# Two-layer diffusion transformer with HGRN and gated-convolution mixers and MLPs

A Trainium2 kernel in Tile, and a series of changes to it. Each change is traced through the code, then its result is given.

The kernel keeps the residual stream transposed in `xT` and runs an HGRN mixer, an MLP, a gated convolution mixer and a second MLP, then a final norm. Each large product splits weights and activations into high and low float32r parts and adds three matmul chains into one PSUM bank. Most weights stream by DMA into `rawp`, are split on ScalarE with VectorE or GpSimd, and wait in `wa` or `wb` until the matmuls have read them. The last column blocks of a projection run in two 256-column halves, so that the norm of one half can overlap other products. Data dependencies and slot releases are tracked automatically, and NOSYNC edges only steer the schedule.

## The inputs

The reference program's inputs, by name, type and shape:

~~~text
x: float32 [1, 512, 1024]
c: float32 [1, 1024]
ctx: float32 [1, 256, 1024]
c_ctx: float32 [1024]
ada_w: float32 [2, 1024, 6144]
ada_b: float32 [2, 6144]
norm1: float32 [2, 1024]
norm2: float32 [2, 1024]
norm_f: float32 [1024]
mlp_w1: float32 [2, 1024, 4096]
mlp_w2: float32 [2, 4096, 1024]
hgrn_w_in: float32 [1, 1024, 5120]
hgrn_lb: float32 [2, 1, 1024]
hgrn_gnorm: float32 [1, 1024]
hgrn_w_out: float32 [1, 1024, 1024]
conv_w_in: float32 [1, 1024, 3072]
conv_w: float32 [1, 3, 1024]
conv_b: float32 [1, 1024]
conv_w_out: float32 [1, 1024, 1024]
~~~

## The kernel

This version passes the check below. Parts that the changes do not touch are left out, as marked.

~~~python
from contextlib import ExitStack
import concourse.bass as bass
import concourse.tile as tile
from concourse import mybir
from concourse.masks import make_identity
from concourse._compat import with_exitstack
F32 = mybir.dt.float32
F32R = mybir.dt.float32r
U8 = mybir.dt.uint8
AF = mybir.ActivationFunctionType
ALU = mybir.AluOpType
PSUM = bass.MemoryType.PSUM
DRAM = bass.MemoryType.DRAM
NOSYNC = mybir.DependencyInfo(mybir.DependencyClass.NoSync, mybir.DependencyReason.DATA)
P = 128
D = 1024
KT = D // P
KH = KT // 2
SEQ = 512
CTX = 256
DFF = 4096
GRID_W = 64
EPS = 1e-6
HEADS = 8
CB = 256
QS = 2.0 ** -60
HALVES = ((0, 256), (256, 512))
FULL = ((0, 512),)
LOGEXP = "natural_log_exp_and_others"
@with_exitstack
def dit_kernel(ctx, tc, x, c, ctx_in, c_ctx, ada_w, ada_b, norm1, norm2, norm_f, mlp_w1, mlp_w2,
               hgrn_w_in, hgrn_lb, hgrn_gnorm, hgrn_w_out, conv_w_in, conv_w, conv_b, conv_w_out, out):
    nc = tc.nc
    const = ctx.enter_context(tc.tile_pool(name="const", bufs=1))
    act = ctx.enter_context(tc.tile_pool(name="act", bufs=KT))
    tmp = ctx.enter_context(tc.tile_pool(name="tmp", bufs=2))
    rawp = ctx.enter_context(tc.tile_pool(name="rawp", bufs=4))
    dram = ctx.enter_context(tc.tile_pool(name="dram", bufs=4, space=DRAM))
    ps_mm = ctx.enter_context(tc.tile_pool(name="ps_mm", bufs=4, space=PSUM))
    ps_st = ExitStack()
    ps_g = ps_st.enter_context(tc.tile_pool(name="ps_g", bufs=2, space=PSUM))
    ps_a = ps_st.enter_context(tc.tile_pool(name="ps_a", bufs=2, space=PSUM))
    hgs = ExitStack()
    was = ExitStack()
    wpool = [was.enter_context(tc.tile_pool(name="wa", bufs=3, side="right"))]
    hcp = hgs.enter_context(tc.tile_pool(name="hcp", bufs=KT))
    sts = ExitStack()
    st = sts.enter_context(tc.tile_pool(name="st", bufs=1))
    def mm_tile(name):
        return ps_mm.tile([P, 512], F32, tag="mm", name=name)
    def a_tile(name):
        return ps_a.tile([P, 512], F32, tag="a", name=name)
    def g_tile(name):
        return ps_g.tile([P, 512], F32, tag="g", name=name)
    def sm_tile(name):
        return ps_sm.tile([P, 512], F32, tag="sm", name=name)
    class Tables:
        def __init__(self):
            self.prev, self.cur = [], []
        def add(self, ins):
            for p in self.prev:
                tc.add_manual_dep(ins.ins, p.ins.name, NOSYNC, reason="table order")
            self.cur.append(ins)
        def switch(self, table=None):
            if self.cur:
                self.prev, self.cur = self.cur, []
            if table is not None:
                self.add(nc.scalar.preload_act_table_set(table))
                self.prev, self.cur = self.cur, []
    tables = Tables()
    weight_dma = [None]
    def dma_w(dst, src):
        ins = nc.sync.dma_start(dst, src)
        if weight_dma[0] is not None:
            tc.add_manual_dep(ins.ins, weight_dma[0].ins.name, NOSYNC, reason="load order")
        return ins
    def dma_next(dst, src):
        weight_dma[0] = dma_w(dst, src)
    def act_fn(*a, **k):
        ins = nc.scalar.activation(*a, **k)
        tables.add(ins)
        return ins
    NT, NCT = SEQ // P, CTX // P
    rowsA = st.tile([P, P], F32, name="rowsA")
    rowsB = st.tile([P, P], F32, name="rowsB")
# ... lines 86 to 90 left out
    c_raw = st.tile([P, 2, KT], F32, name="c_raw")
    dma_next(c_raw[:, 0, :], c.rearrange("o (p j) -> p (o j)", j=KT))
    dma_next(c_raw[:, 1, :], c_ctx.rearrange("(p j) -> p j", j=KT))
    def ada_chunk(k):
        halves = []
        for h in range(2):
            t = st.tile([P, KH, CB], F32, tag="raw0", name=f"adaw{k}_{h}", bufs=5)
            for v in range(2):
                dma_next(t[:, :, v * P:(v + 1) * P], ada_w[0][:, v * D + k * P:v * D + (k + 1) * P]
                         .rearrange("(p j) c -> p j c", j=KT)[:, h * KH:(h + 1) * KH, :])
            halves.append(t)
        return halves
    ada_raw, ada_parts, ada_ps = {0: ada_chunk(0)}, {}, {}
    xt = [st.tile([P, D], F32, tag="xt", name=f"xt{t}", bufs=4) for t in range(NT)]
    for t in range(NT):
        dma_next(xt[t], x[0, t * P:(t + 1) * P, :])
    VA = {}
# ... lines 108 to 120 left out
    ident = const.tile([P, P], F32, name="ident")
    make_identity(nc, ident)
    ones = const.tile([P, P], F32, name="ones")
    nc.gpsimd.memset(ones, 1.0)
    one1 = ones[:, 0:1]
    one_r = const.tile([P, 1], F32R, name="one_r")
    nc.vector.tensor_copy(one_r, one1)
    sel = const.tile([4, 2], F32, name="sel")
    nc.vector.tensor_tensor(out=sel, in0=ident[0:4, 0:2], in1=ident[0:4, 2:4], op=ALU.add)
    eps_t = const.tile([P, 1], F32, name="eps_t")
    nc.gpsimd.memset(eps_t, EPS)
    mz = const.tile([P, SEQ + 1], F32, name="mz")
# ... lines 133 to 137 left out
    for d in range(2):
        mf = st.tile([P, P], F32, name=f"mf{d}")
# ... lines 140 to 143 left out
        mu = const.tile([P, 4, P], U8, name=f"mu{d}")
# ... lines 145 to 147 left out
    for i in range(2):
        t = const.tile([P, 4, P], F32, name=f"scm{i}")
        nc.gpsimd.memset(t, 0.0)
        scm.append(t)
    cs = const.tile([P, KT, 2], F32, name="cs")
    cs_r = st.tile([P, KT, 4], F32R, name="cs_r")
# ... lines 154 to 159 left out
    xT = [const.tile([P, SEQ], F32, name=f"xT{k}") for k in range(KT)]
    pins = {}
    def pin(*names):
        for a, b in zip(names, names[1:]):
            tc.add_manual_dep(pins[b].ins, pins[a].ins.name, NOSYNC, reason="order")
    def rsqrt(v, w, name, n, pool=None):
        if pool is None:
            y0 = tmp.tile([P, 512], F32, tag="y0", name=f"y0_{name}", bufs=2)[:, 0:w]
            t0 = tmp.tile([P, 512], F32, tag="nt", name=f"nt_{name}", bufs=3)[:, 0:w]
        else:
            y0 = pool.tile([P, w], F32, tag="ry", name=f"y0_{name}", bufs=2)
            t0 = pool.tile([P, w], F32, tag="rt", name=f"nt_{name}", bufs=2)
        act_fn(y0, v, AF.Ln, bias=eps_t, scale=1.0 / n)
        pins["exp"] = act_fn(y0, y0, AF.Exp, scale=-0.5)
        nc.vector.tensor_scalar(out=t0, in0=v, scalar1=-0.5 / n, scalar2=-0.5 * EPS, op0=ALU.mult, op1=ALU.add)
        nc.vector.tensor_tensor(out=t0, in0=t0, in1=y0, op=ALU.mult)
        nc.vector.tensor_tensor(out=t0, in0=t0, in1=y0, op=ALU.mult)
        pins["y0"] = nc.vector.scalar_tensor_tensor(out=y0, in0=t0, scalar=1.5, in1=y0, op0=ALU.add, op1=ALU.mult)
        return y0
    def split(t, c0, c1, shift, hi, lo, eng=nc.vector):
        if shift is None:
            nc.scalar.copy(hi[:, c0:c1], t)
            eng.tensor_tensor(out=lo[:, c0:c1], in0=t, in1=hi[:, c0:c1], op=ALU.subtract)
        else:
            i0 = nc.scalar.activation(hi[:, c0:c1], t, AF.Identity, bias=shift)
            i1 = nc.vector.scalar_tensor_tensor(out=lo[:, c0:c1], in0=t, scalar=shift, in1=hi[:, c0:c1],
                                           op0=ALU.add, op1=ALU.subtract)
            return i0, i1
    def h_pair(name, pool=None):
        pool = act if pool is None else pool
        return (pool.tile([P, SEQ], F32R, tag="h_hi", name=f"{name}_hi"),
                pool.tile([P, SEQ], F32R, tag="h_lo", name=f"{name}_lo"))
    ss = st.tile([P, NT + NCT], F32, name="ss")
    def rstd_rows(tiles, o):
        for i, t in enumerate(tiles):
            sq = st.tile([P, D], F32, tag="sqst", name="sqst", bufs=1)
            nc.scalar.activation(sq, t, AF.Square, accum_out=ss[:, o + i:o + i + 1])
        n = len(tiles)
        r = rsqrt(ss[:, o:o + n], n, f"st{o}", D, st)
        ps = a_tile(f"rb{o}")
        for i in range(n):
            nc.tensor.matmul(ps[:, i * P:(i + 1) * P], lhsT=r[:, i:i + 1].broadcast_to([P, P]), rhs=ident,
                             start=True, stop=True)
        rb = st.tile([P, n * P], F32, name=f"rb{o}")
        pins["rb"] = nc.scalar.copy(rb, ps[:, 0:n * P])
        return rb
    n_first = [0]
    def split_first(raw, name):
        hi = st.tile([P, KH, CB], F32R, tag="s_hi", name=f"hi_{name}", bufs=3)
        lo = st.tile([P, KH, CB], F32R, tag="s_lo", name=f"lo_{name}", bufs=3)
        i0 = nc.scalar.copy(hi, raw)
        n_first[0] += 1
        eng = nc.gpsimd if n_first[0] == 2 else nc.vector
        i1 = eng.tensor_tensor(out=lo, in0=raw, in1=hi, op=ALU.subtract)
        pins[name + "_hi"], pins[name + "_lo"] = i0, i1
        return hi, lo
    def first_parts(k):
        raws = ada_raw.get(k) or ada_chunk(k)
        with tc.high_priority():
            ada_parts[k] = [part for h in range(2) for part in split_first(raws[h], f"adst{k}_{h}")]
    def first_rows(k):
        ps = ada_ps[k] = a_tile(f"adst{k}")
        parts = ada_parts.pop(k)
        for i, part in enumerate(parts):
            for j in range(KH):
                nc.tensor.matmul(ps[0:4, 0:CB], lhsT=cs_r[:, i // 2 * KH + j, :], rhs=part[:, j, :],
                                 start=(i + j == 0), stop=(i == len(parts) - 1 and j == KH - 1))
    def transposed(ps, k, tiles):
        for i, t in enumerate(tiles):
            nc.tensor.transpose(ps[:, i * P:(i + 1) * P], t[:, k * P:(k + 1) * P], ident)
        return ps[:, 0:len(tiles) * P]
    colsA = const.tile([P, P], F32, name="colsA")
    colsB = const.tile([P, P], F32, name="colsB")
    vps = a_tile("vps")
    nc.tensor.transpose(vps[:, 0:nb + KT], rowsB[0:nb + KT, :], ident[0:nb + KT, 0:nb + KT])
    nc.vector.tensor_copy(colsB[:, 0:nb + KT], vps[:, 0:nb + KT])
    cols1 = colsB[:, nb:nb + KT]
# ... lines 237 to 240 left out
    for k in range(KT):
        ps = transposed(g_tile("tr") if k in (4, 5) else mm_tile("tr"), k, xt)
        pins[f"xT{k}"] = (nc.scalar.copy if k % 2 == 0 else nc.vector.tensor_copy)(xT[k], ps)
    def vecA(nm, i=0, n=KT):
        o = VA[nm] + i * KT
        return colsA[:, o:o + n]
    def split_half(raw, name, early=False, eng=nc.vector):
        with tc.high_priority():
            hi, lo = [st.tile([P, KH, CB], F32R, tag="xt", name=f"{n}_{name}", bufs=4) if early else
                      wpool[0].tile([P, KH, CB], F32R, tag=n, name=f"{n}_{name}") for n in ("whi", "wlo")]
            pins[name] = nc.scalar.copy(hi, raw)
            eng.tensor_tensor(out=lo, in0=raw, in1=hi, op=ALU.subtract)
        return hi, lo
    def load_half(name, *srcs, **kw):
        raw = rawp.tile([P, KH, CB], F32, tag="raw", name=f"raw_{name}")
        w = CB // len(srcs)
        for i, src in enumerate(srcs):
            dma_next(raw[:, :, i * w:(i + 1) * w], src.rearrange("(k p) c -> p k c", p=P))
        return split_half(raw, name, **kw)
    def load_block(name, *srcs, **kw):
        return [load_half(f"{name}_{h}", *(s[h * KH * P:(h + 1) * KH * P, :] for s in srcs), **kw) for h in range(2)]
    def mm_part(ps, w, ms, rhs, ks, c0, c1, first, last):
        whi, wlo = w
        for k in ks:
            kk = k % KH
            nc.tensor.matmul(ps, lhsT=whi[:, kk, ms], rhs=rhs[k][0][:, c0:c1], start=(k == first), stop=False)
            pins["hi"] = nc.tensor.matmul(ps, lhsT=whi[:, kk, ms], rhs=rhs[k][1][:, c0:c1], start=False, stop=False)
        for k in ks:
            kk = k % KH
            ins = nc.tensor.matmul(ps, lhsT=wlo[:, kk, ms], rhs=rhs[k][0][:, c0:c1], start=False, stop=(k == last))
        return ins
    def mslice(mi):
        return slice(mi * P, (mi + 1) * P)
    def block_products(w, rhs, consume, name, c0, c1, m=0, norm=None, parts=0):
        pss = [mm_tile(f"ps_{name}") for _ in range(2)]
        for h in range(2):
            for mi in range(2):
                ins = mm_part(pss[mi][:, 0:c1 - c0], w[h], mslice(mi), rhs, range(h * KH, (h + 1) * KH), c0, c1,
                              0, KT - 1)
                if norm is not None and 2 * h + mi + 1 == parts:
                    norm(ins)
        for mi in range(2):
            consume(m + mi, pss[mi][:, 0:c1 - c0], c0, c1)
    norms, norms_at = [], [0]
    def later(done, c0, c1):
        norms.append(lambda ins: done(c0, c1, ins))
        norms_at[0] = c1 % SEQ
    def stage(srcs, rhs, consume, name, first=0, last=0, done=None):
        n = len(srcs)
        groups = ([list(range(first))] if first else []) + [[i] for i in range(first, n - last)] + \
            ([list(range(n - last, n))] if last else [])
        for gi, g in enumerate(groups):
            halved = (first > 1 and gi == 0) or (last and gi == len(groups) - 1)
            eng = nc.gpsimd if first and gi < 2 else nc.vector
            ws = [load_block(f"{name}{i}", srcs[i][0], eng=eng) for i in g]
            for (c0, c1) in (HALVES if halved else FULL):
                for w, i in zip(ws, g):
                    norm = norms.pop() if norms and i == g[0] and c0 == norms_at[0] else None
                    block_products(w, rhs, consume, f"{name}{i}", c0, c1, srcs[i][1], norm, 2 if c0 else 3)
                if last and gi == len(groups) - 1 and done is not None:
                    later(done, c0, c1)
            tick(len(g))
    ada_cols = {}
    ada_queue = []
    hold_ada = [True]
    ada_after = [None]
    ada_open = []
    def ada_unit(l, v, j, stt):
        raw = rawp.tile([P, 1, D], F32, tag="araw", name=f"ada_{l}_{v}_{j}", bufs=2)
        dma_w(raw, ada_w[l][:, v * D:(v + 1) * D].rearrange("(p j) c -> p j c", j=KT)[:, j:j + 1, :])
        if j == 0:
            stt["acc"] = tmp.tile([P, D], F32, tag="ada_acc", name=f"acc_{l}_{v}", bufs=1)
        acc = stt["acc"]
        if j == 0:
            ins = nc.vector.tensor_scalar(out=acc, in0=raw[:, 0, :], scalar1=cs[:, 0, 0:1], scalar2=None, op0=ALU.mult)
        else:
            ins = nc.vector.scalar_tensor_tensor(out=acc, in0=raw[:, 0, :], scalar=cs[:, j, 0:1], in1=acc,
                                                 op0=ALU.mult, op1=ALU.add)
        if ada_after[0] is not None:
            tc.add_manual_dep(ins.ins, ada_after[0].ins.name, NOSYNC, reason="order")
        if j == KT // 2:
            ada_finish(ins)
        if j < KT - 1:
            return
        hi = wpool[0].tile([P, KH, CB], F32R, tag="whi", name=f"ahi_{l}_{v}").rearrange("p k c -> p (k c)")
        lo = wpool[0].tile([P, KH, CB], F32R, tag="wlo", name=f"alo_{l}_{v}").rearrange("p k c -> p (k c)")
        nc.scalar.copy(hi, acc)
        nc.vector.tensor_tensor(out=lo, in0=acc, in1=hi, op=ALU.subtract)
        row = rawp.tile([P, 1, D], F32, tag="araw", name=f"row_{l}_{v}", bufs=2)[0:1, 0, :]
        for hf in range(2):
            ps = sm_tile(f"adaps_{l}_{v}_{hf}")
            cc = slice(hf * 512, (hf + 1) * 512)
            nc.tensor.matmul(ps[0:1, :], lhsT=one_r, rhs=hi[:, cc], start=True, stop=False)
            nc.tensor.matmul(ps[0:1, :], lhsT=one_r, rhs=lo[:, cc], start=False, stop=True)
            nc.scalar.copy(row[:, cc], ps[0:1, :])
        scr = dram.tile([1, D], F32, tag="ada_scr", name=f"scr_{l}_{v}")
        nc.gpsimd.dma_start(scr, row)
        col0 = const.tile([P, KT], F32, name=f"adar_{l}_{v}")
        nc.gpsimd.dma_start(col0, scr.rearrange("o (t f) -> f (o t)", f=P))
        ada_open.append((l, v, col0))
    def ada_finish(ins=None):
        while ada_open:
            l, v, col0 = ada_open.pop(0)
            col = const.tile([P, KT], F32, name=f"adac_{l}_{v}")
            first = nc.vector.tensor_tensor(out=col, in0=col0, in1=colsB[:, (l * 6 + v) * KT:(l * 6 + v + 1) * KT],
                                            op=ALU.add)
            if ins is not None:
                tc.add_manual_dep(first.ins, ins.ins.name, NOSYNC, reason="order")
            if v in (1, 4):
                nc.vector.scalar_tensor_tensor(out=col, in0=col, scalar=1.0,
                                               in1=vecA("norm1" if v == 1 else "norm2", l), op0=ALU.add, op1=ALU.mult)
            ada_cols[(l, v)] = col
    def ada_col(l, v):
        if (l, v) not in ada_cols:
            ada_finish()
        return ada_cols[(l, v)]
    def ada_plan(l, vs):
        for v in vs:
            stt = {}
            for j in range(KT):
                ada_queue.append((l, v, j, stt))
    def tick(n=1):
        for _ in range(2 * n):
            if ada_queue and not hold_ada[0]:
                ada_unit(*ada_queue.pop(0))
    h0 = [h_pair(f"h0_{k}") for k in range(KT)]
    hc = [(hcp.tile([P, CTX], F32R, tag="hc_hi", name=f"hc_hi{k}"),
           hcp.tile([P, CTX], F32R, tag="hc_lo", name=f"hc_lo{k}")) for k in range(KT)]
    modc = const.tile([P, 2, KT, 2], F32, name="modc")
    def modulate0(src, r, k, vi, dst):
        n = src.shape[-1]
        t = tmp.tile([P, SEQ], F32, tag="nt", name="mt0", bufs=3)[:, 0:n]
        pins[f"mt{k}"] = nc.vector.scalar_tensor_tensor(out=t, in0=src, scalar=modc[:, 1, k, vi:vi + 1], in1=r,
                                                       op0=ALU.mult, op1=ALU.mult)
        pins[f"hi{k}"], pins[f"lo{k}"] = split(t, 0, n, modc[:, 0, k, vi:vi + 1], *dst)
    def first_vectors(k):
        ps = ada_ps.pop(k)
        rows = st.tile([4, CB], F32, tag="arow", name=f"arow{k}", bufs=2)
        nc.scalar.copy(rows, ps[0:4, 0:CB])
        ps2 = ps[:, CB:]
        for v in range(2):
            nc.tensor.matmul(ps2[:, 2 * v:2 * v + 2], lhsT=rows[:, v * P:(v + 1) * P], rhs=sel, start=True, stop=True)
        dst = modc[:, :, k, :]
        nc.vector.tensor_tensor(out=dst, in0=ps2[:, 0:4].rearrange("p (v q) -> p v q", v=2),
# ... lines 385 to 389 left out
    def wcols(part, hp):
        return W0[:, part * D + hp * CB:part * D + (hp + 1) * CB]
    def fcols(hd):
        return [W0[:, d * D + hd * P:d * D + (hd + 1) * P] for d in range(2)]
    def rows_half(h, *srcs):
        return [s_[h * KH * P:(h + 1) * KH * P, :] for s_ in srcs]
    def context_products(pc, w):
        for d in range(2):
            for h in range(2):
                mm_part(pc[:, d * CTX:(d + 1) * CTX], w[h], mslice(d), hc, range(h * KH, (h + 1) * KH), 0, CTX, 0, KT - 1)
# ... lines 400 to 403 left out
    def other_vectors():
# ... lines 405 to 410 left out
        lb_e = st.tile([P, 16], F32, name="lb_e")
        lb_s = st.tile([P, 16], F32, name="lb_s")
        lb_m = st.tile([P, 16], F32, name="lb_m")
        lb = const.tile([P, 16], F32, name="lb")
        lb1 = const.tile([P, 16], F32, name="lb1")
        lb1n = const.tile([P, 16], F32, name="lb1n")
        lbig = const.tile([P, 16], F32, name="lbig")
# ... lines 418 to 426 left out
        gnq = const.tile([P, KT], F32, name="gnq")
        nc.vector.tensor_scalar(out=gnq, in0=vecA("gnorm"), scalar1=1.0 / QS, scalar2=None, op0=ALU.mult)
        return lb, lb1, lb1n, lbig, gnq
    def first_half(b, h):
        first_w[b].append(load_half(f"{b}0_{h}", *rows_half(h, *first_src[b]), early=(b == "q" and h > 0),
                                    eng=nc.gpsimd if h == 0 else nc.vector))
# ... lines 433 to 436 left out
    for k in range(KT):
# ... lines 438 to 446 left out
        if k == 4:
            xc = [st.tile([P, D], F32, tag="xt", name=f"xc{t}", bufs=4) for t in range(NCT)]
# ... lines 449 to 475 left out
    ps_sm = ctx.enter_context(tc.tile_pool(name="ps_sm", bufs=3, space=PSUM, reuse_waits="tile"))
    ps_o = ctx.enter_context(tc.tile_pool(name="ps_o", bufs=1, space=PSUM, reuse_waits="tile"))
    tables.switch()
    hg = hgs.enter_context(tc.tile_pool(name="hg", bufs=2, reuse_waits="tile"))
    ada_plan(0, (2, 3, 4))
    yT = [hg.tile([P, SEQ], F32, tag="yT", name=f"yT{k}", bufs=HEADS) for k in range(HEADS)]
    def ht(tag, name, w=SEQ, bufs=2):
        return hg.tile([P, w], F32, tag=tag, name=name, bufs=bufs)
    def col(t, d, hd):
        return t[:, d * KT + hd:d * KT + hd + 1]
    def context_sigmoid(z, hd):
        kc = ht("kc", f"kc_{hd}", 2 * CTX, 1)
        act_fn(kc, z, AF.Sigmoid)
        return kc
    def logs(zs, hd):
# ... lines 491 to 494 left out
        R = {}
# ... lines 496 to 568 left out
    def latent_sigmoid(z, d, hd):
        kk = ht("k", f"k_{hd}_{d}", SEQ, 3)
        act_fn(kk, z, AF.Sigmoid)
        zb = ht("de", f"zb_{hd}_{d}", SEQ, 4)
        nc.vector.tensor_scalar(out=zb, in0=z, scalar1=col(lbig, d, hd), scalar2=None, op0=ALU.add)
        return kk, zb
# ... lines 575 to 595 left out
    def scores(o, d, hd):
        ps = sm_tile(f"sc_{hd}_{d}")
        f = d
        for n in range(4):
            s = slice(n * P, (n + 1) * P)
            nc.tensor.matmul(ps[:, s], lhsT=o["kt"][:, s], rhs=o["qt"][:, s], start=True, stop=True)
            nc.tensor.matmul(ps[64 * f:64 * f + 64, n * P + 64 * (1 - f):n * P + 64 * (1 - f) + 64],
                             lhsT=o["kl"][:, n * 64:n * 64 + 64], rhs=o["ql"][:, n * 64:n * 64 + 64],
                             start=True, stop=True)
        nc.vector.copy_predicated(scm[d], pm[d], ps.rearrange("p (n t) -> p n t", t=P))
    def states(o, d, s0, v, name):
# ... lines 607 to 616 left out
        S = {order[0]: s0}
# ... lines 618 to 623 left out
    def recurrence(hd, ops, s0, v):
        S = []
# ... lines 626 to 628 left out
        scs = tmp.tile([P, SEQ], F32, tag="nt", name=f"scs_{hd}", bufs=3)
        nc.vector.tensor_tensor(out=scs.rearrange("p (n t) -> p n t", t=P), in0=scm[0], in1=scm[1], op=ALU.add)
        po = ps_o.tile([P, SEQ], F32, tag="o", name=f"po{hd}")
# ... lines 632 to 636 left out
        osq = tmp.tile([P, SEQ], F32, tag="nt", name=f"osq_{hd}", bufs=3)
        nc.scalar.activation(osq, po, AF.Square, scale=1.0 / QS)
        nc.scalar.copy(yT[hd], po)
        pr = ps_o.tile([P, SEQ], F32, tag="o", name=f"oms_{hd}")
        nc.tensor.matmul(pr, lhsT=ones, rhs=osq, start=True, stop=True)
        return pr
    def readout(hd, pr, gate):
        r = rsqrt(pr, SEQ, f"o{hd}", P)
        y = yT[hd]
        nc.vector.scalar_tensor_tensor(out=y, in0=y, scalar=gnq[:, hd:hd + 1], in1=r, op0=ALU.mult, op1=ALU.mult)
        nc.gpsimd.tensor_tensor(out=y, in0=y, in1=gate, op=ALU.mult)
    def silu_part(part, hp, qg):
        def f(m, ps, c0, c1):
            s = ht("qg", f"qg{part}_{hp}_{m}", SEQ, 4)
            act_fn(s, ps, AF.Sigmoid)
            nc.vector.scalar_tensor_tensor(out=s, in0=s, scalar=QS if part == 3 else 1.0, in1=ps,
                                           op0=ALU.mult, op1=ALU.mult)
            qg[(part, m)] = s
        return f
    def forget_products(hp, mi):
        hd = 2 * hp + mi
        zs = {}
# ... lines 659 to 670 left out
    def value_products(hp):
        wv = load_block(f"v{hp}", wcols(2, hp))
        vl = hg.tile([P, 4, CB], F32, tag="vl", name=f"vl{hp}", bufs=1)
        vc = hg.tile([P, 2, CB], F32, tag="vc", name=f"vc{hp}", bufs=1)
        jobs = [(hc, vc, 0), (hc, vc, 1), (h0, vl, 0), (h0, vl, 1), (h0, vl, 2), (h0, vl, 3)]
        for j0 in (0, 2, 4):
            pss = [mm_tile("psv") for _ in range(2)]
            for h in range(2):
                whi, wlo = wv[h]
                for (src, dst, t), ps in zip(jobs[j0:j0 + 2], pss):
                    tk = slice(t * P, (t + 1) * P)
                    for kk in range(KH):
# ... lines 683 to 685 left out
                        nc.tensor.matmul(ps[:, 0:CB], lhsT=src[k][1][:, tk], rhs=whi[:, kk, :], start=False,
                                         stop=(k == KT - 1))
            for (src, dst, t), ps in zip(jobs[j0:j0 + 2], pss):
                nc.scalar.copy(dst[:, t, :], ps[:, 0:CB])
        return vl, vc
    y2 = []
    def y_split(hd, eng=nc.vector):
        pr = h_pair(f"y_{hd}")
        split(yT[hd], 0, SEQ, None, *pr, eng)
        y2.append(pr)
    late = []
    for hp in range(4):
        hold_ada[0] = hp == 0
        qg = {}
        if hp == 0:
            for part, b in ((3, "q"), (4, "g")):
                for mi in range(2):
                    silu_part(part, 0, qg)(mi, first_ps[(b, mi)], 0, SEQ)
        else:
            block_products(load_block(f"p3_{hp}", wcols(3, hp)), h0, silu_part(3, hp, qg), f"p3_{hp}", 0, SEQ)
            tick()
        zA = forget_products(hp, 0)
        tick()
        tables.switch(LOGEXP)
        A, B = 2 * hp, 2 * hp + 1
# ... lines 711 to 713 left out
        s0 = context_states(kcA, A, vc[:, :, 0:P])
        for f in late:
            f()
        late = []
        tick()
        prA = recurrence(A, oA, s0, vl[:, :, 0:P])
# ... lines 720 to 726 left out
        if hp > 0:
            tables.switch()
            block_products(load_block(f"p4_{hp}", wcols(4, hp)), h0, silu_part(4, hp, qg), f"p4_{hp}", 0, SEQ)
            tick()
            tables.switch(LOGEXP)
# ... lines 732 to 735 left out
        prB = recurrence(B, oB, s0, vl[:, :, P:])
        late = [lambda B=B, prB=prB, g=qg[(4, 1)]: readout(B, prB, g)]
        if hp < 3:
            tables.switch()
    for f in late:
        f()
    tick(len(ada_queue))
    ada_finish()
    for hd in range(KH, HEADS):
        y_split(hd)
    def col_blocks(w, r0=0):
        return [(w[r0:r0 + D, i * CB:(i + 1) * CB], 2 * i) for i in range(D // CB)]
    class Residual:
        def __init__(self, gate, name, norm=True):
            self.gate, self.name, self.norm, self.post = gate, name, norm, None
            if norm:
                self.acc = ssp.tile([P, SEQ], F32, tag="ss_acc", name=f"ss_{name}")
        def __call__(self, m, ps, c0, c1):
            nc.vector.scalar_tensor_tensor(out=xT[m][:, c0:c1], in0=ps, scalar=ada_col(*self.gate)[:, m:m + 1],
                                           in1=xT[m][:, c0:c1], op0=ALU.mult, op1=ALU.add)
            if not self.norm:
                return
            if m == 0:
                nc.scalar.activation(self.acc[:, c0:c1], xT[m][:, c0:c1], AF.Square)
            else:
                sq = tmp.tile([P, SEQ], F32, tag="nt", name=f"sq_{self.name}", bufs=3)
                nc.scalar.activation(sq[:, c0:c1], xT[m][:, c0:c1], AF.Square)
                if self.post is not None and m == KT - 1:
                    self.sq = sq
                else:
                    nc.vector.tensor_tensor(out=self.acc[:, c0:c1], in0=self.acc[:, c0:c1], in1=sq[:, c0:c1], op=ALU.add)
            if self.post is not None:
                self.post(m, c0, c1)
        def rstd(self, c0, c1):
            ps = sm_tile(f"ms_{self.name}")
            pins["ms"] = nc.tensor.matmul(ps[:, 0:c1 - c0], lhsT=ones, rhs=self.acc[:, c0:c1], start=True, stop=True)
            return rsqrt(ps[:, 0:c1 - c0], c1 - c0, self.name, D)
        def modulate(self, l, va, vs, pool=None):
            self.h = []
            def f(c0, c1, ins=None):
                a, sh = ada_col(l, va), ada_col(l, vs)
                with tc.high_priority():
                    r = self.rstd(c0, c1)
                    if ins is not None:
                        tc.add_manual_dep(pins["ms"].ins, ins.ins.name, NOSYNC, reason="order")
                    for k in range(KT):
                        if c0 == 0:
                            self.h.append(h_pair(f"h_{self.name}{k}", pool if k >= KH else None))
                        t = tmp.tile([P, SEQ], F32, tag="nt", name=f"mt_{self.name}", bufs=3)[:, 0:c1 - c0]
                        nc.vector.scalar_tensor_tensor(out=t, in0=xT[k][:, c0:c1], scalar=a[:, k:k + 1], in1=r,
                                                       op0=ALU.mult, op1=ALU.mult)
                        ada_after[0] = split(t, c0, c1, sh[:, k:k + 1], *self.h[k])[1]
            return f
    hgs.close()
    wb = ctx.enter_context(tc.tile_pool(name="wb", bufs=5, reuse_waits="tile"))
    ssp = ctx.enter_context(tc.tile_pool(name="ssp", bufs=1, reuse_waits="tile"))
    hx = ctx.enter_context(tc.tile_pool(name="hx", bufs=KH, reuse_waits="tile"))
    res = Residual((0, 2), "a0h", norm=False)
    for i in range(4):
        w = load_half(f"woa{i}", hgrn_w_out[0][0:KH * P, i * CB:(i + 1) * CB])
        for mi in range(2):
            ps = mm_tile(f"ps_woa{i}")
            pins[f"woa{i}{mi}"] = mm_part(ps, w, mslice(mi), y2, range(KH), 0, SEQ, 0, KH - 1)
            res(2 * i + mi, ps, 0, SEQ)
    pin("woa01", "ctr7")
    res = Residual((0, 2), "a0")
    done = res.modulate(0, 4, 3, hx)
    for g in ((0,), (1,), (2, 3)):
        ws = [load_half(f"wob{i}", hgrn_w_out[0][KH * P:, i * CB:(i + 1) * CB]) for i in g]
        for (c0, c1) in (HALVES if len(g) > 1 else FULL):
            for i, w in zip(g, ws):
                for mi in range(2):
                    ps = mm_tile(f"ps_wob{i}")[:, 0:c1 - c0]
                    ins = mm_part(ps, w, mslice(mi), y2, range(KH, KT), c0, c1, KH, KT - 1)
                    res(2 * i + mi, ps, c0, c1)
                if i == 2 and c0 > 0:
                    done(0, c0, ins)
            if c0 > 0:
                later(done, c0, c1)
    h1 = res.h
    wpool[0] = wb
    was.close()
    up = ctx.enter_context(tc.tile_pool(name="up", bufs=10, reuse_waits="tile"))
    def u_pair(name):
        return (up.tile([P, SEQ], F32R, tag="u_hi", name=f"{name}_hi"), up.tile([P, SEQ], F32R, tag="u_lo", name=f"{name}_lo"))
    def mlp(l, h, then):
        res = None
        for g in range(4):
            u = [u_pair(f"u{l}_{g}_{k}") for k in range(KT)]
            def hidden(m, ps, c0, c1):
                r = up.tile([P, SEQ], F32, tag="mr", name="mr", bufs=3)
                r = r[:, 0:c1 - c0]
                nc.scalar.activation(r, ps, AF.Relu)
                nc.scalar.activation(u[m][0][:, c0:c1], r, AF.Square)
                nc.vector.tensor_tensor(out=r, in0=r, in1=r, op=ALU.mult)
                nc.vector.tensor_tensor(out=u[m][1][:, c0:c1], in0=r, in1=u[m][0][:, c0:c1], op=ALU.subtract)
            stage([(mlp_w1[l][:, g * D + i * CB:g * D + (i + 1) * CB], 2 * i) for i in range(4)], h, hidden,
                  f"w1_{l}_{g}_", 2 if g == 0 else 0, 0)
            last = g == 3
            res = Residual((l, 5), f"m{l}_{g}", norm=last)
            stage(col_blocks(mlp_w2[l], g * D), u, res, f"w2_{l}_{g}_", 0, 2 if last else 0, then(res) if last else None)
        return res
    ada_plan(0, (5,))
    ada_plan(1, (1, 0, 2, 4, 3, 5))
    h2 = mlp(0, h1, lambda res: res.modulate(1, 1, 0)).h
    uc = [u_pair(f"uc_{k}") for k in range(KT)]
    hold = {}
    def conv_consume(which):
        def f(m, ps, c0, c1):
            if which == "c":
                if (m, "c") not in hold:
                    hold[(m, "c")] = hx.tile([P, SEQ], F32, tag="h_hi", name=f"cc{m}")
                nc.scalar.copy(hold[(m, "c")][:, c0:c1], ps)
            elif which == "x":
                cc = hold[(m, "c")]
                nc.vector.tensor_tensor(out=cc[:, c0:c1], in0=cc[:, c0:c1], in1=ps, op=ALU.mult)
                if c1 < SEQ:
                    return
                y = hx.tile([P, SEQ], F32, tag="h_lo", name=f"cy{m}")
                nc.vector.tensor_scalar(out=y, in0=cc, scalar1=vecA("conv_w", 1)[:, m:m + 1],
                                        scalar2=vecA("conv_b")[:, m:m + 1], op0=ALU.mult, op1=ALU.add)
                z3 = cc.rearrange("p (r t) -> p r t", t=GRID_W)
                y3 = y.rearrange("p (r t) -> p r t", t=GRID_W)
                nc.vector.scalar_tensor_tensor(out=y3[:, :, 1:], in0=z3[:, :, :-1], scalar=vecA("conv_w", 0)[:, m:m + 1],
                                               in1=y3[:, :, 1:], op0=ALU.mult, op1=ALU.add)
                nc.vector.scalar_tensor_tensor(out=y3[:, :, :-1], in0=z3[:, :, 1:], scalar=vecA("conv_w", 2)[:, m:m + 1],
                                               in1=y3[:, :, :-1], op0=ALU.mult, op1=ALU.add)
                hold[(m, "y")] = y
            else:
                y = hold[(m, "y")]
                nc.vector.tensor_tensor(out=y[:, c0:c1], in0=y[:, c0:c1], in1=ps, op=ALU.mult)
                split(y[:, c0:c1], c0, c1, None, *uc[m])
        return f
    Wc = conv_w_in[0]
    for fp in range(4):
        blk = lambda part: (Wc[:, part * D + fp * CB:part * D + (fp + 1) * CB], 2 * fp)
        if fp == 0:
            ws = [load_block(f"cvf{p_}", blk(p_)[0], eng=nc.gpsimd) for p_ in (1, 2)]
            for (c0, c1) in HALVES:
                for w, kind in zip(ws, ("c", "x")):
                    norm = norms.pop() if norms else None
                    block_products(w, h2, conv_consume(kind), f"cvf{kind}", c0, c1, 0, norm, 3)
            tick(2)
        else:
            stage([blk(1)], h2, conv_consume("c"), f"cvc{fp}")
            stage([blk(2)], h2, conv_consume("x"), f"cvx{fp}")
        stage([blk(0)], h2, conv_consume("b"), f"cvb{fp}", 1 if fp == 0 else 0)
    tick(len(ada_queue))
    ada_finish()
    res = Residual((1, 2), "a1")
    stage(col_blocks(conv_w_out[0]), uc, res, "cwo", 0, 2, res.modulate(1, 4, 3))
    fin = ctx.enter_context(tc.tile_pool(name="fin", bufs=2, reuse_waits="tile"))
    def final(res):
        xf = [hx.tile([P, SEQ], F32, tag="h_hi" if k % 2 else "h_lo", name=f"xf{k}") for k in range(KT)]
        def scaled(m, c0, c1):
            nc.scalar.activation(xf[m][:, c0:c1], xT[m][:, c0:c1], AF.Copy, scale=vecA("norm_f")[:, m:m + 1])
        res.post = scaled
        def f(c0, c1, ins=None):
            with tc.high_priority():
                pts, rs = {}, {}
                for hf in range(2):
                    for t in range(2):
                        tk = slice(c0 + t * P, c0 + (t + 1) * P)
                        ps = sm_tile(f"pt{hf}") if hf == 0 else mm_tile(f"pt{hf}")
                        for k in range(KH):
                            nc.tensor.transpose(ps[:, k * P:(k + 1) * P], xf[hf * KH + k][:, tk], ident)
                        pts[(t, hf)] = ps
                pr = ps_o.tile([P, SEQ], F32, tag="o", name="msf")
                for t in range(2):
                    for i, part in enumerate((res.acc, res.sq)):
                        nc.tensor.matmul(pr[:, t:t + 1], lhsT=part[:, c0 + t * P:c0 + (t + 1) * P], rhs=one1,
                                         start=(i == 0), stop=(i == 1))
                r = rsqrt(pr[:, 0:2], 2, f"fin{c0}", D, fin)
                for t in range(2):
                    tk = slice(c0 + t * P, c0 + (t + 1) * P)
                    for hf in range(2):
                        ob = act.tile([P, SEQ], F32, tag="h_hi" if hf else "h_lo", name="ob")
                        if hf == 0:
                            nc.vector.tensor_scalar(out=ob, in0=pts[(t, hf)], scalar1=r[:, t:t + 1], scalar2=None, op0=ALU.mult)
                        else:
                            nc.scalar.activation(ob, pts[(t, hf)], AF.Copy, scale=r[:, t:t + 1])
                        nc.sync.dma_start(out[0, tk, hf * SEQ:(hf + 1) * SEQ], ob)
        return f
    mlp(1, res.h, final)
    norms.pop()(None)
_INS = ['x', 'c', 'ctx', 'c_ctx', 'ada_w', 'ada_b', 'norm1', 'norm2', 'norm_f', 'mlp_w1', 'mlp_w2',
        'hgrn_w_in', 'hgrn_lb', 'hgrn_gnorm', 'hgrn_w_out', 'conv_w_in', 'conv_w', 'conv_b', 'conv_w_out']
_OUTS = [((1, 512, 1024), 'float32')]
def kernel(**inputs):
    import numpy as _np
    import concourse.bacc as _bacc
    import concourse.tile as _tile
    from concourse import mybir as _mybir
    from concourse.bass_utils import run_bass_kernel_spmd as _run
    nc = _bacc.Bacc("TRN2", target_bir_lowering=False, num_devices=1)
    arrays, args = {}, []
    for name in _INS:
        a = _np.ascontiguousarray(inputs[name])
        arrays[f"in_{name}_dram"] = a
        args.append(nc.dram_tensor(f"in_{name}_dram", a.shape, _mybir.dt.from_np(a.dtype), kind="ExternalInput").ap())
    for i, (shape, dtype) in enumerate(_OUTS):
        dt = _mybir.dt.from_np(_np.dtype(dtype))
        args.append(nc.dram_tensor(f"out_{i}_dram", shape, dt, kind="ExternalOutput").ap())
    with _tile.TileContext(nc) as tc:
        dit_kernel(tc, *args)
    r = _run(nc, [arrays], core_ids=[0])
    got = tuple(r.results[0][f"out_{i}_dram"] for i in range(len(_OUTS)))
    return got[0]
~~~

## The check

Each version is built for the chip and then run in the instruction-level simulator with its race detector on. The run must end, and the outputs must be finite and agree with the reference within bounds. A version can fail by a data race (a PSUM bank conflict among them), a semaphore race, a deadlock, NaN or inf, wrong values, a read of memory that it has not written, or a refusal by the build. The simulator fills memory that was never written with NaN and refuses most reads of bytes that still belong to an earlier tile. Tile gives a tile its slot at its first write; tiles of one tag take their slots in the order in which the code first writes them, while other ready work may be reordered; a deadlock over slots is found when the kernel is built.

## Change 1, to the kernel above

~~~diff
--- before.py
+++ after.py
@@ -264,27 +264,20 @@
         for k in ks:
             kk = k % KH
             nc.tensor.matmul(ps, lhsT=whi[:, kk, ms], rhs=rhs[k][0][:, c0:c1], start=(k == first), stop=False)
-            pins["hi"] = nc.tensor.matmul(ps, lhsT=whi[:, kk, ms], rhs=rhs[k][1][:, c0:c1], start=False, stop=False)
+            nc.tensor.matmul(ps, lhsT=whi[:, kk, ms], rhs=rhs[k][1][:, c0:c1], start=False, stop=False)
         for k in ks:
             kk = k % KH
             ins = nc.tensor.matmul(ps, lhsT=wlo[:, kk, ms], rhs=rhs[k][0][:, c0:c1], start=False, stop=(k == last))
         return ins
     def mslice(mi):
         return slice(mi * P, (mi + 1) * P)
-    def block_products(w, rhs, consume, name, c0, c1, m=0, norm=None, parts=0):
+    def block_products(w, rhs, consume, name, c0, c1, m=0):
         pss = [mm_tile(f"ps_{name}") for _ in range(2)]
         for h in range(2):
             for mi in range(2):
-                ins = mm_part(pss[mi][:, 0:c1 - c0], w[h], mslice(mi), rhs, range(h * KH, (h + 1) * KH), c0, c1,
-                              0, KT - 1)
-                if norm is not None and 2 * h + mi + 1 == parts:
-                    norm(ins)
+                mm_part(pss[mi][:, 0:c1 - c0], w[h], mslice(mi), rhs, range(h * KH, (h + 1) * KH), c0, c1, 0, KT - 1)
         for mi in range(2):
             consume(m + mi, pss[mi][:, 0:c1 - c0], c0, c1)
-    norms, norms_at = [], [0]
-    def later(done, c0, c1):
-        norms.append(lambda ins: done(c0, c1, ins))
-        norms_at[0] = c1 % SEQ
     def stage(srcs, rhs, consume, name, first=0, last=0, done=None):
         n = len(srcs)
         groups = ([list(range(first))] if first else []) + [[i] for i in range(first, n - last)] + \
@@ -295,10 +288,9 @@
             ws = [load_block(f"{name}{i}", srcs[i][0], eng=eng) for i in g]
             for (c0, c1) in (HALVES if halved else FULL):
                 for w, i in zip(ws, g):
-                    norm = norms.pop() if norms and i == g[0] and c0 == norms_at[0] else None
-                    block_products(w, rhs, consume, f"{name}{i}", c0, c1, srcs[i][1], norm, 2 if c0 else 3)
+                    block_products(w, rhs, consume, f"{name}{i}", c0, c1, srcs[i][1])
                 if last and gi == len(groups) - 1 and done is not None:
-                    later(done, c0, c1)
+                    done(c0, c1)
             tick(len(g))
     ada_cols = {}
     ada_queue = []
@@ -768,16 +760,14 @@
                 self.post(m, c0, c1)
         def rstd(self, c0, c1):
             ps = sm_tile(f"ms_{self.name}")
-            pins["ms"] = nc.tensor.matmul(ps[:, 0:c1 - c0], lhsT=ones, rhs=self.acc[:, c0:c1], start=True, stop=True)
+            nc.tensor.matmul(ps[:, 0:c1 - c0], lhsT=ones, rhs=self.acc[:, c0:c1], start=True, stop=True)
             return rsqrt(ps[:, 0:c1 - c0], c1 - c0, self.name, D)
         def modulate(self, l, va, vs, pool=None):
             self.h = []
-            def f(c0, c1, ins=None):
+            def f(c0, c1):
                 a, sh = ada_col(l, va), ada_col(l, vs)
                 with tc.high_priority():
                     r = self.rstd(c0, c1)
-                    if ins is not None:
-                        tc.add_manual_dep(pins["ms"].ins, ins.ins.name, NOSYNC, reason="order")
                     for k in range(KT):
                         if c0 == 0:
                             self.h.append(h_pair(f"h_{self.name}{k}", pool if k >= KH else None))
@@ -806,12 +796,10 @@
             for i, w in zip(g, ws):
                 for mi in range(2):
                     ps = mm_tile(f"ps_wob{i}")[:, 0:c1 - c0]
-                    ins = mm_part(ps, w, mslice(mi), y2, range(KH, KT), c0, c1, KH, KT - 1)
+                    mm_part(ps, w, mslice(mi), y2, range(KH, KT), c0, c1, KH, KT - 1)
                     res(2 * i + mi, ps, c0, c1)
-                if i == 2 and c0 > 0:
-                    done(0, c0, ins)
-            if c0 > 0:
-                later(done, c0, c1)
+            if len(g) > 1:
+                done(c0, c1)
     h1 = res.h
     wpool[0] = wb
     was.close()
@@ -873,8 +861,7 @@
             ws = [load_block(f"cvf{p_}", blk(p_)[0], eng=nc.gpsimd) for p_ in (1, 2)]
             for (c0, c1) in HALVES:
                 for w, kind in zip(ws, ("c", "x")):
-                    norm = norms.pop() if norms else None
-                    block_products(w, h2, conv_consume(kind), f"cvf{kind}", c0, c1, 0, norm, 3)
+                    block_products(w, h2, conv_consume(kind), f"cvf{kind}", c0, c1, 0)
             tick(2)
         else:
             stage([blk(1)], h2, conv_consume("c"), f"cvc{fp}")
@@ -890,7 +877,7 @@
         def scaled(m, c0, c1):
             nc.scalar.activation(xf[m][:, c0:c1], xT[m][:, c0:c1], AF.Copy, scale=vecA("norm_f")[:, m:m + 1])
         res.post = scaled
-        def f(c0, c1, ins=None):
+        def f(c0, c1):
             with tc.high_priority():
                 pts, rs = {}, {}
                 for hf in range(2):
@@ -917,7 +904,6 @@
                         nc.sync.dma_start(out[0, tk, hf * SEQ:(hf + 1) * SEQ], ob)
         return f
     mlp(1, res.h, final)
-    norms.pop()(None)
 _INS = ['x', 'c', 'ctx', 'c_ctx', 'ada_w', 'ada_b', 'norm1', 'norm2', 'norm_f', 'mlp_w1', 'mlp_w2',
         'hgrn_w_in', 'hgrn_lb', 'hgrn_gnorm', 'hgrn_w_out', 'conv_w_in', 'conv_w', 'conv_b', 'conv_w_out']
 _OUTS = [((1, 512, 1024), 'float32')]
~~~

The change calls `done(c0, c1)` directly after each half instead of queueing it through `later` and `norms`, and drops the order edges on `pins["ms"]`. Two things are to be checked: whether `self.acc` holds every block's contribution to a half when `done` is called for it, and whether the `h_pair` and PSUM slots that `modulate` and `final` take come free without those edges.

In the last `wob` group `g` is `(2, 3)`. Blocks 0 and 1 have already passed `m` 0 to 3 through `res` for all 512 columns, and each pass of `HALVES` adds `m` 4 to 7 before `done(c0, c1)`. `stage` with `last` at 2 splits its four blocks the same way. In `final`, `res.sq` carries `m` 7 and is read before the next half rebinds it. All eight contributions are therefore traced before a matmul reads `self.acc[:, c0:c1]`, and that read depends on them without a pin.

`act` has 8 slots per tag. `h1` takes four, which `y2[0:4]` release after the `woa` products, while `y2[4:8]` keep the rest; `hx` supplies the other four pairs. The later `modulate` calls follow the last `wob`, `w1` or conv reads of the pairs that held their eight `act` slots. Per half, `final` takes two of 3 `sm` slots, two of 4 `mm` slots and the `o` slot. The writes of `ob` and `rsqrt` free them; these need that half's sums and transposes, and `act` slots that the last `w1` reads release. The dropped edges carried order alone.

Verdict: it passes the check.

Result: the version passed the check.

## Change 2, to the kernel above

~~~diff
--- before.py
+++ after.py
@@ -873,8 +873,7 @@
             ws = [load_block(f"cvf{p_}", blk(p_)[0], eng=nc.gpsimd) for p_ in (1, 2)]
             for (c0, c1) in HALVES:
                 for w, kind in zip(ws, ("c", "x")):
-                    norm = norms.pop() if norms else None
-                    block_products(w, h2, conv_consume(kind), f"cvf{kind}", c0, c1, 0, norm, 3)
+                    block_products(w, h2, conv_consume(kind), f"cvf{kind}", c0, c1, 0)
             tick(2)
         else:
             stage([blk(1)], h2, conv_consume("c"), f"cvc{fp}")
~~~

The change removes the `norms.pop()` from the first conv group, so its `block_products` calls run without a `norm`. Two things are to be checked: whether columns 256 to 512 of `h2` are written before the `cvf` products read them, and whether every entry that `later` leaves in `norms` is taken by a call that precedes all readers of its columns.

In the last `w2` stage of `mlp(0, ...)`, `later(done, 0, 256)` sets `norms_at[0]` to 256, and block 2's second-half call pops that entry. After the second half, `later(done, 256, 512)` leaves one entry and sets `norms_at[0]` to 0. So only columns 0 to 256 of `h2` have writers when the conv loop starts. Its pass with `c0` at 256 reads `rhs[k][0][:, c0:c1]`, beginning with the high tile of `h2[0]`, and no earlier write of those columns exists to wait for.

The remaining entry is popped by `stage([blk(0)], h2, ...)`: its pass is `FULL`, `c0` is 0 and `parts` is 3. `done` thus follows all `cvf` readers and three of the four parts of that block.

`h2` needs all 8 `h_hi` slots of `act`, four last owned by `y2[4:8]` and four by `h1[0:4]`. Writing half 0 gives `h2[0]` its slot, but the bytes from column 256 still belong to the earlier tile, and the simulator refuses the read.

Verdict: it reads memory that it has not written, or goes out of bounds.

Result: the version read memory that it had not written, or went out of bounds.

~~~text
RuntimeError: Attempt to read data for sbuf tensor h_m0_30_hi_7611 (id: 1118) accessed memory that's potentially conflicting with
  - y_4_hi_4390 (line 190, id: 639)
~~~

## Change 3, on top of change 1

~~~diff
--- before.py
+++ after.py
@@ -275,7 +275,8 @@
         pss = [mm_tile(f"ps_{name}") for _ in range(2)]
         for h in range(2):
             for mi in range(2):
-                mm_part(pss[mi][:, 0:c1 - c0], w[h], mslice(mi), rhs, range(h * KH, (h + 1) * KH), c0, c1, 0, KT - 1)
+                pins[f"block{h}{mi}"] = mm_part(pss[mi][:, 0:c1 - c0], w[h], mslice(mi), rhs,
+                                                range(h * KH, (h + 1) * KH), c0, c1, 0, KT - 1)
         for mi in range(2):
             consume(m + mi, pss[mi][:, 0:c1 - c0], c0, c1)
     def stage(srcs, rhs, consume, name, first=0, last=0, done=None):
@@ -289,6 +290,10 @@
             for (c0, c1) in (HALVES if halved else FULL):
                 for w, i in zip(ws, g):
                     block_products(w, rhs, consume, f"{name}{i}", c0, c1, srcs[i][1])
+                    if first > 1 and gi == 0 and c0 == 0 and i == 0:
+                        pin("block11", "ms256")
+                    if last and c0 > 0 and i == g[0] and "ms0" in pins:
+                        pin("block01", "ms0")
                 if last and gi == len(groups) - 1 and done is not None:
                     done(c0, c1)
             tick(len(g))
@@ -760,14 +765,16 @@
                 self.post(m, c0, c1)
         def rstd(self, c0, c1):
             ps = sm_tile(f"ms_{self.name}")
-            nc.tensor.matmul(ps[:, 0:c1 - c0], lhsT=ones, rhs=self.acc[:, c0:c1], start=True, stop=True)
+            pins[f"ms{c0}"] = nc.tensor.matmul(ps[:, 0:c1 - c0], lhsT=ones, rhs=self.acc[:, c0:c1], start=True, stop=True)
             return rsqrt(ps[:, 0:c1 - c0], c1 - c0, self.name, D)
         def modulate(self, l, va, vs, pool=None):
             self.h = []
-            def f(c0, c1):
+            def f(c0, c1, ins=None):
                 a, sh = ada_col(l, va), ada_col(l, vs)
                 with tc.high_priority():
                     r = self.rstd(c0, c1)
+                    if ins is not None:
+                        tc.add_manual_dep(pins["ms"].ins, ins.ins.name, NOSYNC, reason="order")
                     for k in range(KT):
                         if c0 == 0:
                             self.h.append(h_pair(f"h_{self.name}{k}", pool if k >= KH else None))
@@ -796,11 +803,15 @@
             for i, w in zip(g, ws):
                 for mi in range(2):
                     ps = mm_tile(f"ps_wob{i}")[:, 0:c1 - c0]
-                    mm_part(ps, w, mslice(mi), y2, range(KH, KT), c0, c1, KH, KT - 1)
+                    ins = mm_part(ps, w, mslice(mi), y2, range(KH, KT), c0, c1, KH, KT - 1)
+                    if c0 > 0:
+                        pins.setdefault(f"wob{i}{mi}", ins)
                     res(2 * i + mi, ps, c0, c1)
             if len(g) > 1:
                 done(c0, c1)
+    pin("wob21", "ms0")
     h1 = res.h
+    del pins["ms0"]
     wpool[0] = wb
     was.close()
     up = ctx.enter_context(tc.tile_pool(name="up", bufs=10, reuse_waits="tile"))
@@ -862,6 +873,8 @@
             for (c0, c1) in HALVES:
                 for w, kind in zip(ws, ("c", "x")):
                     block_products(w, h2, conv_consume(kind), f"cvf{kind}", c0, c1, 0)
+                    if c0 == 0 and kind == "c":
+                        pin("block11", "ms256")
             tick(2)
         else:
             stage([blk(1)], h2, conv_consume("c"), f"cvc{fp}")
~~~

The change records block products and the `rstd` matmuls in `pins` and adds `pin` edges that place `ms0` and `ms256` behind chosen products. Two things are to be checked: whether the product recorded as `block11` is independent of the `ms256` pinned behind it, and whether `pins["ms0"]` at each `pin("block01", "ms0")` names a matmul on which that `block01` does not depend.

In `mlp`'s first stage `block11` ends block 0's call with `c0` at 0, which reads columns 0 to 256 of `h`. `ms256` comes from the preceding `done(256, 512)` and feeds only columns 256 to 512. The `cvf` loop has the same split, so `block11` does not need `ms256`.

`pins["ms0"]` is set by `rstd` at `c0` 0. In the last stages of `mlp(0, ...)` and `cwo` it is set one half before the pin, and `block01` reads `u` or `uc`, made earlier. In `mlp(1, res.h, final)`, `done` is `final`'s `f`, which fills `pr` without `rstd`, so `"ms0"` still names the `a1` matmul. There `block01` reads `u` of group 3, made by `w1` products from `h`, whose columns 0 to 256 need that `ms0`. The pin puts `ms0` behind its own descendant.

No `w1` product of `mlp(1, ...)` can issue. Blocks 0 and 1 keep four of the 5 `whi` slots in `wb`, block 2's first half takes the fifth, and its second half waits. Its raw tile, block 3's two and `w2`'s first fill the 4 `raw` slots, so the next load waits too.

Verdict: it deadlocks.

Result: the version deadlocked.

~~~text
DeadlockException: Deadlock detected!
Tile whi_w1_1_0_2_1_9523 (needed by I-9525, InstTensorCopy from kernel.py::251) is waiting for a slot of tag 'whi' of pool 'wb' (bufs=5); all of that tag's slots are held by whi_w1_1_0_0_0_9253, whi_w1_1_0_0_1_9259, whi_w1_1_0_1_0_9265, whi_w1_1_0_1_1_9271, whi_w1_1_0_2_0_9517.
Tile raw_w2_1_0_0_1_9665 (needed by I-9666, InstDMACopy from kernel.py::73) is waiting for a slot of tag 'raw' of pool 'rawp' (bufs=4); all of that tag's slots are held by raw_w1_1_0_2_1_9521, raw_w1_1_0_3_0_9587, raw_w1_1_0_3_1_9593, raw_w2_1_0_0_0_9659.
If the tiles on a line above must be live at the same time, raise bufs= for their tag or give some of them another tag.
  line 938, in kernel: with _tile.TileContext(nc) as tc:
~~~
